# Attention mixer schedule: score products run two units ahead across head-group boundaries, one value-projection slab moved a group earlier, filler slots redistributed

A Trainium2 kernel in raw Bass, reviewed for correctness before it was run.

## The reference

~~~python
import math
import jax, jax.numpy as jnp
from jax import lax
import numpy as np
D_MODEL = 1024
BATCH = 1
SEQ = 512
DEPTH = 2
HEAD_DIM = 64
SWA_Q_HEADS = 8
SWA_KV_HEADS = 2
SWA_GROUP = SWA_Q_HEADS // SWA_KV_HEADS
SWA_WINDOW = 128
MOBA_HEADS = 8
MOBA_BLOCK = 256
MOBA_TOPK = 3
MOBA_Q_CHUNK = 128
HGRN_HEADS = 8
HGRN_DK = D_MODEL // HGRN_HEADS
HGRN_DV = D_MODEL // HGRN_HEADS
HGRN_WIDTH = HGRN_HEADS * HGRN_DK
HGRN_CHUNK = 64
D_FF = 2816
N_EVEN = (DEPTH + 1) // 2
N_ODD = DEPTH // 2
DEEPNORM_ALPHA = (2 * DEPTH) ** 0.25
DEEPNORM_BETA = (8 * DEPTH) ** -0.25
FFN_RES_WEIGHT = 0.5
LN_EPS = 1e-5
RMS_EPS = 1e-6
ATTN_SCALE = HEAD_DIM ** -0.5
SWA_Q_W = SWA_Q_HEADS * HEAD_DIM
SWA_KV_W = SWA_KV_HEADS * HEAD_DIM
MOBA_W = MOBA_HEADS * HEAD_DIM
EVEN_SPLITS = (SWA_Q_W, SWA_Q_W + SWA_KV_W, SWA_Q_W + 2 * SWA_KV_W,
               SWA_Q_W + 2 * SWA_KV_W + MOBA_W, SWA_Q_W + 2 * SWA_KV_W + 2 * MOBA_W)
EVEN_IN_WIDTH = SWA_Q_W + 2 * SWA_KV_W + 3 * MOBA_W
EVEN_OUT_WIDTH = SWA_Q_W + MOBA_W
kernel_name = "hybrid_swa_moba_hgrn2_deepnorm_macaron"
def layer_norm(x, g, b):
    xf = x.astype(jnp.float32)
    mu = jnp.mean(xf, axis=-1, keepdims=True)
    var = jnp.mean(jnp.square(xf - mu), axis=-1, keepdims=True)
    return ((xf - mu) * lax.rsqrt(var + LN_EPS) * g.astype(jnp.float32) + b.astype(jnp.float32)).astype(x.dtype)
def rms_norm(x, g):
    xf = x.astype(jnp.float32)
    return xf * lax.rsqrt(jnp.mean(jnp.square(xf), axis=-1, keepdims=True) + RMS_EPS) * g.astype(jnp.float32)
def swiglu(x, w1, w3, w2):
    return (jax.nn.silu(x @ w1) * (x @ w3)) @ w2
def alibi_slopes(n):
    return 2.0 ** (-8.0 * jnp.arange(1, n + 1, dtype=jnp.float32) / n)
def swa_sink_attention(q, k, v, sinks, slopes):
    B, S = q.shape[0], q.shape[1]
    W = SWA_WINDOW
    nb = S // W
    f32 = jnp.float32
    qb = q.reshape(B, nb, W, SWA_KV_HEADS, SWA_GROUP, HEAD_DIM).astype(f32)
    kb = k.reshape(B, nb, W, SWA_KV_HEADS, HEAD_DIM).astype(f32)
    vb = v.reshape(B, nb, W, SWA_KV_HEADS, HEAD_DIM).astype(f32)
    pad = ((0, 0), (1, 0), (0, 0), (0, 0), (0, 0))
    kk = jnp.concatenate([jnp.pad(kb, pad)[:, :-1], kb], axis=2)
    vv = jnp.concatenate([jnp.pad(vb, pad)[:, :-1], vb], axis=2)
    scores = jnp.einsum('bnqhgd,bnkhd->bnhgqk', qb, kk) * ATTN_SCALE
    qi = jnp.arange(W)[:, None]
    kj = jnp.arange(2 * W)[None, :]
    dist = qi + W - kj
    band = (dist >= 0) & (dist < W)
    not_before_start = (jnp.arange(nb)[:, None, None] > 0) | (kj[None] >= W)
    valid = band[None] & not_before_start
    logits = scores - slopes.astype(f32)[:, :, None, None] * dist.astype(f32)
    logits = jnp.where(valid[None, :, None, None], logits, -jnp.inf)
    sink = sinks.astype(f32)[None, None, :, :, None, None]
    m = jnp.maximum(jnp.max(logits, axis=-1, keepdims=True), sink)
    p = jnp.exp(logits - m)
    denom = jnp.sum(p, axis=-1, keepdims=True) + jnp.exp(sink - m)
    o = jnp.einsum('bnhgqk,bnkhd->bnqhgd', p / denom, vv)
    return o.reshape(B, S, SWA_KV_HEADS * SWA_GROUP * HEAD_DIM)
def moba_attention(q, k, v, slopes):
    B, S, H, Dh = q.shape
    f32 = jnp.float32
    Sp = -(-S // MOBA_BLOCK) * MOBA_BLOCK
    pad = ((0, 0), (0, Sp - S), (0, 0), (0, 0))
    q = jnp.pad(q, pad)
    k = jnp.pad(k, pad)
    v = jnp.pad(v, pad)
    nb = Sp // MOBA_BLOCK
    nq = Sp // MOBA_Q_CHUNK
    Q = MOBA_Q_CHUNK
    K = min(MOBA_TOPK, nb)
    qh = jnp.transpose(q, (0, 2, 1, 3)).astype(f32)
    kb = jnp.transpose(k, (0, 2, 1, 3)).astype(f32).reshape(B, H, nb, MOBA_BLOCK, Dh)
    vb = jnp.transpose(v, (0, 2, 1, 3)).astype(f32).reshape(B, H, nb, MOBA_BLOCK, Dh)
    kmean = jnp.mean(kb, axis=3)
    q_chunks = qh.reshape(B, H, nq, Q, Dh).transpose(2, 0, 1, 3, 4)
    bidx = jnp.arange(B)[:, None, None, None]
    hidx = jnp.arange(H)[None, :, None, None]
    blk_pos = jnp.arange(MOBA_BLOCK)
    slope = slopes.astype(f32)[None, :, None, None]
    def one_chunk(args):
        c, qc = args
        t = c * Q + jnp.arange(Q)
        own = (c * Q) // MOBA_BLOCK
        gate = jnp.einsum('bhqd,bhnd->bhqn', qc, kmean)
        gate = jnp.where(jnp.arange(nb) < own, gate, -jnp.inf)
        top_val, top_idx = lax.top_k(gate, K)
        sel_ok = top_val > -jnp.inf
        kg = kb[bidx, hidx, top_idx]
        vg = vb[bidx, hidx, top_idx]
        s_sel = jnp.einsum('bhqd,bhqjkd->bhqjk', qc, kg) * ATTN_SCALE
        pos_sel = top_idx[..., None] * MOBA_BLOCK + blk_pos
        d_sel = (t[None, None, :, None, None] - pos_sel).astype(f32)
        s_sel = jnp.where(sel_ok[..., None], s_sel - slope[..., None] * d_sel, -jnp.inf)
        k_own = lax.dynamic_index_in_dim(kb, own, axis=2, keepdims=False)
        v_own = lax.dynamic_index_in_dim(vb, own, axis=2, keepdims=False)
        s_own = jnp.einsum('bhqd,bhkd->bhqk', qc, k_own) * ATTN_SCALE
        d_own = t[:, None] - (own * MOBA_BLOCK + blk_pos)[None, :]
        s_own = jnp.where(d_own >= 0, s_own - slope * d_own.astype(f32), -jnp.inf)
        n_sel = K * MOBA_BLOCK
        logits = jnp.concatenate([s_sel.reshape(B, H, Q, n_sel), s_own], axis=-1)
        p = jax.nn.softmax(logits, axis=-1)
        p_sel = p[..., :n_sel].reshape(B, H, Q, K, MOBA_BLOCK)
        p_own = p[..., n_sel:]
        return (jnp.einsum('bhqjk,bhqjkd->bhqd', p_sel, vg)
                + jnp.einsum('bhqk,bhkd->bhqd', p_own, v_own))
    out = lax.map(one_chunk, (jnp.arange(nq), q_chunks))
    out = out.transpose(1, 0, 3, 2, 4).reshape(B, Sp, H * Dh)
    return out[:, :S]
def hybrid_attention(x, w_in, sinks, w_out):
    B, S, _ = x.shape
    proj = x @ w_in
    qa, ka, va, qb, kb, vb = jnp.split(proj, EVEN_SPLITS, axis=-1)
    slopes = alibi_slopes(SWA_Q_HEADS + MOBA_HEADS)
    oa = swa_sink_attention(
        qa.reshape(B, S, SWA_KV_HEADS, SWA_GROUP, HEAD_DIM),
        ka.reshape(B, S, SWA_KV_HEADS, HEAD_DIM),
        va.reshape(B, S, SWA_KV_HEADS, HEAD_DIM),
        sinks.reshape(SWA_KV_HEADS, SWA_GROUP),
        slopes[:SWA_Q_HEADS].reshape(SWA_KV_HEADS, SWA_GROUP))
    ob = moba_attention(
        qb.reshape(B, S, MOBA_HEADS, HEAD_DIM),
        kb.reshape(B, S, MOBA_HEADS, HEAD_DIM),
        vb.reshape(B, S, MOBA_HEADS, HEAD_DIM),
        slopes[SWA_Q_HEADS:])
    o = jnp.concatenate([oa, ob], axis=-1).astype(x.dtype)
    return o @ w_out
def hgrn2(x, w_in, norm_g, w_out, lb):
    B, S, _ = x.shape
    f32 = jnp.float32
    proj = x @ w_in
    q, f, i, g = jnp.split(proj, 4, axis=-1)
    ff = f.astype(f32)
    lbf = lb.astype(f32)
    log_f = jnp.logaddexp(jnp.log(lbf), jnp.log1p(-lbf) + jax.nn.log_sigmoid(ff))
    k = (1.0 - lbf) * jax.nn.sigmoid(-ff)
    q = jax.nn.silu(q.astype(f32))
    v = i.astype(f32)
    nc = S // HGRN_CHUNK
    C = HGRN_CHUNK
    def to_chunks(a, dim):
        return a.reshape(B, nc, C, HGRN_HEADS, dim).transpose(1, 0, 3, 2, 4)
    qs, ks, gs = to_chunks(q, HGRN_DK), to_chunks(k, HGRN_DK), to_chunks(log_f, HGRN_DK)
    vs = to_chunks(v, HGRN_DV)
    causal = jnp.tril(jnp.ones((C, C), dtype=bool))
    def step(state, inp):
        qc, kc, vc, gc = inp
        b = jnp.cumsum(gc, axis=2)
        o_inter = jnp.einsum('bhtk,bhkv->bhtv', qc * jnp.exp(b), state)
        diff = b[:, :, :, None, :] - b[:, :, None, :, :]
        decay = jnp.exp(jnp.where(causal[:, :, None], diff, -jnp.inf))
        a = jnp.einsum('bhtk,bhsk,bhtsk->bhts', qc, kc, decay)
        o_intra = jnp.einsum('bhts,bhsv->bhtv', a, vc)
        b_last = b[:, :, -1:, :]
        new_state = (jnp.exp(b_last[:, :, 0, :])[..., None] * state
                     + jnp.einsum('bhsk,bhsv->bhkv', kc * jnp.exp(b_last - b), vc))
        return new_state, o_inter + o_intra
    state0 = jnp.zeros((B, HGRN_HEADS, HGRN_DK, HGRN_DV), f32)
    _, o = lax.scan(step, state0, (qs, ks, vs, gs))
    o = o.transpose(1, 0, 3, 2, 4).reshape(B, S, HGRN_HEADS, HGRN_DV)
    o = rms_norm(o, norm_g).reshape(B, S, HGRN_WIDTH) * jax.nn.silu(g.astype(f32))
    return o.astype(x.dtype) @ w_out
def setup_inputs(seed: int = 0) -> dict:
    key = jax.random.key(seed)
    ks = jax.random.split(key, 13)
    f32 = jnp.float32
    def nrm(k, shape, scale):
        return jax.random.normal(k, shape, f32) * scale
    return {
        "x": nrm(ks[0], (BATCH, SEQ, D_MODEL), 1.0),
        "ffn_w1": nrm(ks[1], (DEPTH, 2, D_MODEL, D_FF), D_MODEL ** -0.5),
        "ffn_w3": nrm(ks[2], (DEPTH, 2, D_MODEL, D_FF), D_MODEL ** -0.5),
        "ffn_w2": nrm(ks[3], (DEPTH, 2, D_FF, D_MODEL), D_FF ** -0.5 * DEEPNORM_BETA),
        "ln_g": 1.0 + nrm(ks[4], (DEPTH, 3, D_MODEL), 0.02),
        "ln_b": nrm(ks[5], (DEPTH, 3, D_MODEL), 0.02),
        "attn_w_in": nrm(ks[6], (N_EVEN, D_MODEL, EVEN_IN_WIDTH), D_MODEL ** -0.5),
        "attn_sinks": nrm(ks[7], (N_EVEN, SWA_Q_HEADS), 1.0),
        "attn_w_out": nrm(ks[8], (N_EVEN, EVEN_OUT_WIDTH, D_MODEL), EVEN_OUT_WIDTH ** -0.5 * DEEPNORM_BETA),
        "hgrn_w_in": nrm(ks[9], (N_ODD, D_MODEL, 4 * HGRN_WIDTH), D_MODEL ** -0.5),
        "hgrn_norm_g": 1.0 + nrm(ks[10], (N_ODD, HGRN_DV), 0.02),
        "hgrn_w_out": nrm(ks[11], (N_ODD, HGRN_WIDTH, D_MODEL), HGRN_WIDTH ** -0.5 * DEEPNORM_BETA),
        "hgrn_lower_bounds": nrm(ks[12], (DEPTH, HGRN_WIDTH), 0.1),
    }
def reference(x, ffn_w1, ffn_w3, ffn_w2, ln_g, ln_b, attn_w_in, attn_sinks, attn_w_out,
              hgrn_w_in, hgrn_norm_g, hgrn_w_out, hgrn_lower_bounds):
    lbs = jnp.cumsum(jax.nn.softmax(hgrn_lower_bounds.astype(jnp.float32), axis=0), axis=0)
    lbs = lbs - lbs[0:1]
    for l in range(DEPTH):
        j = l // 2
        h = swiglu(x, ffn_w1[l, 0], ffn_w3[l, 0], ffn_w2[l, 0])
        x = layer_norm(DEEPNORM_ALPHA * x + FFN_RES_WEIGHT * h, ln_g[l, 0], ln_b[l, 0])
        if l % 2 == 0:
            h = hybrid_attention(x, attn_w_in[j], attn_sinks[j], attn_w_out[j])
        else:
            h = hgrn2(x, hgrn_w_in[j], hgrn_norm_g[j], hgrn_w_out[j], lbs[l])
        x = layer_norm(DEEPNORM_ALPHA * x + h, ln_g[l, 1], ln_b[l, 1])
        h = swiglu(x, ffn_w1[l, 1], ffn_w3[l, 1], ffn_w2[l, 1])
        x = layer_norm(DEEPNORM_ALPHA * x + FFN_RES_WEIGHT * h, ln_g[l, 2], ln_b[l, 2])
    return x
_drawn_inputs = setup_inputs
def setup_inputs(seed=0):
    import zlib
    import numpy as np
    out = dict(_drawn_inputs(seed))
    spreads = {}
    factors = {'attn_sinks': 8.0, 'hgrn_norm_g': 23.349, 'hgrn_lower_bounds': 8.0}
    for name, (base, spread) in spreads.items():
        noise = np.random.default_rng([zlib.crc32(name.encode()), seed]).standard_normal(out[name].shape)
        drawn = base * np.exp(spread * noise) if base else spread * noise
        out[name] = __import__('jax').numpy.asarray(drawn.astype(out[name].dtype))
    for name, factor in factors.items():
        out[name] = (out[name] * factor).astype(out[name].dtype)
    return out
~~~

## The kernel before

This version passed the check below.

Parts that the change does not touch are left out, as marked.

~~~python
import numpy as np
import concourse.bass as bass
from concourse import mybir
from contextlib import ExitStack
F32 = mybir.dt.float32
F32R = mybir.dt.float32r
I32 = mybir.dt.int32
ALU = mybir.AluOpType
ACT = mybir.ActivationFunctionType
AX = mybir.AxisListType
P = 128
D = 1024
T = 512
DFF = 2816
NT = T // P
DC = D // P
GW = 256
NG = DFF // GW
SLAB = 2048
RING = 3
HALF = D // 2
ALPHA = 4.0 ** 0.25
LN_EPS = 1e-5 / (ALPHA * ALPHA)
RMS_EPS = 1e-6
LEVELS = [1, 2, 4, 8, 16, 32, 64]
MASK_STEPS = 1 + 2 * len(LEVELS)
TABLE_STEPS = 4 * 3 + 4 * 2
BLOCKS = 18
ARENA = 15360
FREE_AT_START = 4
HD = 64
SCALE = HD ** -0.5
SLOPES = [2.0 ** (-8.0 * (i + 1) / 16) for i in range(16)]
WINDOW = 128
FAR = 1.0e30
CH = 128
PHASES = [("ffn", (0, 0), (0, 0), 0.5), ("attn", 0, (0, 1), 1.0), ("ffn", (0, 1), (0, 2), 0.5),
          ("ffn", (1, 0), (1, 0), 0.5), ("hgrn", 0, (1, 1), 1.0), ("ffn", (1, 1), (1, 2), 0.5)]
SIZES = {"ffn": (3 * NG, NG), "attn": (13, 4), "hgrn": (20, 4)}
def layout(phases):
    out, s, k = [], 0, 0
    for ph in phases:
        out.append((s, k))
        s += SIZES[ph[0]][0]
        k += SIZES[ph[0]][1]
    return out, s
HGRN_PART = {"q": 0, "f": 1, "v": 2, "g": 3}
MIXER_SLABS = {
    "attn": ([("kv", 0), ("q", 0)],
             [[("q", 1), ("kb", 2)], [("q", 2), ("down", 0)],
              [("vb", 2), ("kb", 3), ("q", 3), ("down", 1)], [("vb", 3), ("down", 2)]]),
    "hgrn": ([("f", 0), ("q", 0)],
             [[("v", 0), ("g", 0), ("f", 1), ("q", 1), ("g", 1)], [("v", 1), ("down", 0), ("f", 2), ("q", 2), ("g", 2)],
              [("v", 2), ("f", 3), ("q", 3), ("down", 1)], [("v", 3), ("g", 3), ("down", 2)]]),
}
UNITS = [0, 4, 8, 16, 24]
def mixer_slabs(kind):
    first, between = MIXER_SLABS[kind]
    return first + [x for names in between for x in names] + [("down", 3)]
def blocks_until(kind, name, group):
    slabs = mixer_slabs(kind)
    return 2 * sum(x[0] != "down" for x in slabs[:slabs.index((name, group)) + 1])
def mixer_schedule(kind):
    steps, at = [], 2
    for g in range(4):
        fill = []
        for name, _ in MIXER_SLABS[kind][1][g]:
            fill += [("quarter", at, c) for c in range(4)]
            at += 1
        own = []
        if kind == "attn":
            a, b = UNITS[g], UNITS[g + 1]
            if g == 0:
                own += [("scores", 0), ("scores", 1)]
            if g >= 2:
                steps += fill[:4]
                fill = fill[4:]
            for u in range(a, b):
                own += [("turn_probs", u)] + ([("scores", u + 2)] if u + 2 < b else []) + [None, ("values", u), None]
            if g < 3:
                own += [("scores", b), ("scores", b + 1)]
            own.append(("turn_out", g))
            tail = []
        else:
            own = [x for a in range(0 if g == 0 else 2, 8) for x in (("level", g, a), None)]
            own += [("turn_keys", g), None, ("updates", g), None]
            tail, fill = fill[-4:], fill[:-4]
        gaps, put, seen = own.count(None), 0, 0
        for step in own:
            if step is not None:
                if step[0] == "updates":
                    steps += fill[put:4]
                    put = max(put, 4)
                steps.append(step)
                continue
            seen += 1
            upto = max(put, len(fill) * seen // gaps)
            steps += fill[put:upto]
            put = upto
        if kind == "hgrn":
            steps.append(("outputs", g))
            if g < 3:
                steps.append(("level", g + 1, 0))
            steps.append(("norm", g))
            steps += tail[:2]
            if g < 3:
                steps.append(("level", g + 1, 1))
            steps += tail[2:]
            steps.append(("turn_out", g))
    return steps
SWA_UNIT = ([(0, [0]), (1, [0, 1]), (2, [1, 2]), (3, [2, 3])], P)
MOBA_UNITS = [([(0, [0]), (2, [0, 1, 2]), (1, [0, 1])], 0), ([(3, [0, 1, 2, 3])], 0)]
def attention_unit(u):
    if u < 8:
        return u, SWA_UNIT[0], SWA_UNIT[1], True
    return 8 + (u - 8) // 2, *MOBA_UNITS[u % 2], u % 2 == 1
def decay_at(m):
    return 2 * T - 4 * T // m
def two_bank_units(u):
    return min(u, 8) + (max(u - 8, 0) + 1) // 2
def build_trunk(nc, x_in, w1, w3, w2, ln_g, ln_b, aw_in, sinks, aw_out, hw_in, hnorm, hw_out, lbs_in, out,
                phases=None):
    phases = PHASES if phases is None else phases
    bases, n_slabs = layout(phases)
    ffn_index = [sum(p[0] == "ffn" for p in phases[:n]) for n in range(len(phases))]
    last_phase = len(phases) - 1
    with ExitStack() as ctx:
        def sb(name, shape, dt=F32):
            return ctx.enter_context(nc.sbuf_tensor(name, shape, dt))
        def sem(name):
            return ctx.enter_context(nc.semaphore(name))
        raw = sb("raw", [P, RING, SLAB])
        w_hi = sb("w_hi", [P, RING, SLAB], F32R)
        w_lo = sb("w_lo", [P, RING, SLAB], F32R)
        x = sb("x", [P, NT, D])
        xt_hi = sb("xt_hi", [P, DC, T], F32R)
        xt_lo = sb("xt_lo", [P, DC, T], F32R)
        lng = sb("lng", [P, D])
        lnb = sb("lnb", [P, D])
        stats = sb("stats", [P, 2, 6])
        meanvar = sb("meanvar", [P, NT, 2])
        vareps = sb("vareps", [P, NT])
        rstd = sb("rstd", [P, NT])
        neghalf = sb("neghalf", [P, 8])
        ident = sb("ident", [P, P])
        gate = sb("gate", [P, 2, T])
        hid = sb("hid", [P, 2, T])
        h_hi = sb("h_hi", [P, 2, T], F32R)
        h_lo = sb("h_lo", [P, 2, T], F32R)
        psum = ctx.enter_context(nc.psum_tensor("psum", [P, 8 * T], F32))
        bank = [psum[:, i * T:(i + 1) * T] for i in range(8)]
        arena = sb("arena", [P, ARENA])
        cursor = [0]
        def cut(*shape):
            n = int(np.prod(shape))
            part = arena[:, cursor[0]:cursor[0] + n]
            cursor[0] += n
            assert cursor[0] <= ARENA
            if len(shape) == 2:
                return part.rearrange("p (a b) -> p a b", b=shape[1])
            if len(shape) == 3:
                return part.rearrange("p (a b c) -> p a b c", b=shape[1], c=shape[2])
            return part
        q_t = cut(2, 2, T)
        k_swa = cut(2, T)
        k_moba = cut(2, 2, T)
        v_swa = cut(NT, P)
        v_moba = cut(2, NT, GW)
        dist_swa = cut(7 * P)
        dist_moba = [cut(6 * P), cut(4 * P)]
        probs = cut(3, 7 * P)
        probs_t = cut(2, 7 * P)
        att_out = cut(NT, GW)
        cursor[0] = 0
        decay = cut(2, 2, T)
        qp = cut(2, 2, T)
        ks = cut(2, 2, T)
        values = cut(2, NT, GW)
        out_gate = cut(2, NT, GW)
        block_decay = cut(2 * T)
        squares = block_decay[:, 0:2 * T].rearrange("p (a b) -> p a b", b=P)
        within = cut(2, T)
        keys_tok = cut(2, T)
        normed = keys_tok.rearrange("p h n -> p (h n)").rearrange("p (t n) -> p t n", n=GW)
        state = cut(2, 3, P)
        sig_pos, sig_neg = gate, hid
        neg_max = sb("neg_max", [P, 3, 4])
        sums = sb("sums", [P, 4, 4])
        sink_part = sb("sink_part", [P, 4, 4])
        inv_sum = sb("inv_sum", [P, 4])
        total = sb("total", [P, 4])
        sink_b = sb("sink_b", [P, 8])
        neg_sink = sb("neg_sink", [P, 8])
        norm_b = sb("norm_b", [P, P])
        lb_rows = sb("lb_rows", [16, P])
        lb_t = sb("lb_t", [P, 2, 8])
        lb_m = sb("lb_m", [P, 8])
        lb_e = sb("lb_e", [P, 2, 8])
        lb_r = sb("lb_r", [P, 8])
        lower = sb("lower", [P, 8])
        span = sb("span", [P, 8])
        pair_mask_f = hid[:, 0, 0:7 * 64].rearrange("p (a b) -> p a b", b=64)
        pair_mask = sb("pair_mask", [P, 7, 64], mybir.dt.uint8)
        mean_sq = sb("mean_sq", [P, 8])
        rms_in = sb("rms_in", [P, 8])
        rms = sb("rms", [P, 8])
        x_loaded = sem("x_loaded")
        ident_zeroed = sem("ident_zeroed")
        consts_ready = sem("consts_ready")
        raw_landed = [sem(f"raw_landed{i}") for i in range(RING)]
        hi_ready = sem("hi_ready")
        lo_ready = sem("lo_ready")
        up1_done = sem("up1_done")
        up3_done = sem("up3_done")
        gate_done = sem("gate_done")
        hid_done = sem("hid_done")
        h_hi_done = sem("h_hi_done")
        h_lo_done = sem("h_lo_done")
        y_done = sem("y_done")
        y_added = sem("y_added")
        par_loaded = [sem(f"par_loaded{i}") for i in range(2)]
        stat_done = sem("stat_done")
        var_ready = sem("var_ready")
        rstd_ready = sem("rstd_ready")
        centred = sem("centred")
        ln_done = sem("ln_done")
        turn_done = sem("turn_done")
        xt_hi_done = sem("xt_hi_done")
        xt_lo_done = sem("xt_lo_done")
        out_stored = sem("out_stored")
        small_loaded = sem("small_loaded")
        lb_turned = sem("lb_turned")
        lb_exp = sem("lb_exp")
        set_up = sem("set_up")
        masks_step = sem("masks_step")
        proj_done = sem("proj_done")
        proj_kept = sem("proj_kept")
        kv_halves = sem("kv_halves")
        kv_copied = [sem(f"kv_copied{i}") for i in range(2)]
        scores_done = sem("scores_done")
        scores_kept = sem("scores_kept")
        max_ready = sem("max_ready")
        neg_max_ready = sem("neg_max_ready")
        exp_done = sem("exp_done")
        probs_turned = sem("probs_turned")
        probs_t_act = sem("probs_t_act")
        probs_t_dve = sem("probs_t_dve")
        head_done = sem("head_done")
        head_kept = sem("head_kept")
        out_turned = sem("out_turned")
        keys_ready = sem("keys_ready")
        level_done = sem("level_done")
        level_kept = sem("level_kept")
        level_step = sem("level_step")
        gate_normed = sem("gate_normed")
        keys_turned = sem("keys_turned")
        keys_tok_ready = sem("keys_tok_ready")
        updates_done = sem("updates_done")
        states_ready = sem("states_ready")
        outputs_done = sem("outputs_done")
        squares_done = sem("squares_done")
        rms_asked = sem("rms_asked")
        rms_ready = sem("rms_ready")
        normed_ready = sem("normed_ready")
        users = []
        for n, ph in enumerate(phases):
            K0 = bases[n][1]
            if ph[0] == "ffn":
                G0 = NG * ffn_index[n]
                users += [(up1_done, 2 * G0 + 2, 2), (up3_done, 2 * G0 + 2, 2)]
                for g in range(1, NG):
                    users += [(up1_done, 2 * (G0 + g) + 2, 2), (y_done, 8 * (K0 + g), 8),
                              (up3_done, 2 * (G0 + g) + 2, 2)]
                users.append((y_done, 8 * (K0 + NG), 8))
            else:
                first_block = BLOCKS * sum(p[0] != "ffn" for p in phases[:n])
                blocks = 0
                for name, g in mixer_slabs(ph[0]):
                    if name == "down":
                        users.append((y_done, 8 * (K0 + g + 1), 8))
                    else:
                        blocks += 2
                        users.append((proj_done, first_block + blocks, 2))
        LAST_BANKS = bank[4:8] + bank[0:4]
        mixers_before = [sum(p[0] != "ffn" for p in phases[:n]) for n in range(len(phases))]
# ... lines 286 to 293 left out
        def _(sp):
# ... lines 295 to 315 left out
            for n, (kind, wi, ln, _w) in enumerate(phases):
# ... lines 317 to 334 left out
                else:
                    for s, (name, g) in enumerate(mixer_slabs(kind)):
                        if s == RING:
                            load_params(n)
                        if kind == "attn":
                            swa, moba = 8 * HD, 8 * HD + 4 * HD
                            col = {"q": g * GW if g < 2 else moba + (g - 2) * GW, "kv": swa,
                                   "kb": moba + 512 + (g - 2) * GW, "vb": moba + 1024 + (g - 2) * GW}
                            src = down_slab(aw_out[0], g) if name == "down" else \
                                aw_in[0][:, col[name]:col[name] + GW].rearrange("(c p) n -> p c n", p=P)
                        else:
                            src = down_slab(hw_out[0], g) if name == "down" else \
                                hw_in[0][:, HGRN_PART[name] * D + g * GW:HGRN_PART[name] * D + (g + 1) * GW]\
                                .rearrange("(c p) n -> p c n", p=P)
# ... lines 349 to 354 left out
        def _(pool):
# ... lines 356 to 399 left out
            for n, (kind, wi, ln, _w) in enumerate(phases):
# ... lines 401 to 411 left out
                else:
# ... lines 413 to 418 left out
                    for at, step in enumerate(plan):
                        if step[0] == "quarter" and step[2] == 3 and s0 + step[1] + RING < n_slabs:
                            if any(x[0] == "outputs" for x in plan[at + 1:at + 3]):
                                held_back.append(s0 + step[1] + RING)
                            else:
                                low(s0 + step[1] + RING)
# ... lines 425 to 441 left out
        def _(act):
# ... lines 443 to 479 left out
            def keep_block(kind, slabs, s, j, block):
# ... lines 481 to 489 left out
                elif name == "kv":
                    op = act.activation(v_swa, src.rearrange("p (t n) -> p t n", n=P), ACT.Copy)
                elif name == "kb":
                    op = act.activation(k_moba[:, g % 2, j, :], src, ACT.Copy)
                elif name == "vb":
                    op = act.activation(v_moba[:, g % 2, 2 * j:2 * j + 2, :], two_tiles, ACT.Copy)
                elif name == "f":
# ... lines 497 to 504 left out
                else:
                    op = act.activation(values[:, g % 2, 2 * j:2 * j + 2, :], two_tiles, ACT.Copy)
                op.then_inc(proj_kept, 1)
                if name == "kv" and j == 0:
# ... lines 509 to 534 left out
            for n, (kind, wi, ln, _w) in enumerate(phases):
# ... lines 536 to 555 left out
                else:
# ... lines 557 to 563 left out
                    for step in plan:
                        if step[0] == "quarter":
                            name = slabs[step[1]][0]
                            if name != "down" and step[2] % 2 == 1:
                                keep_block(kind, slabs, step[1], step[2] // 2, block)
                                block += 1
                            if step[2] == 3 and s0 + step[1] + RING < n_slabs:
                                high(s0 + step[1] + RING)
                        elif step[0] == "scores":
                            exponentials(step[1])
                        elif step[0] == "turn_probs":
                            probs_first_bank(step[1])
                        elif step[0] == "turn_keys":
# ... lines 577 to 579 left out
                        elif step[0] == "outputs":
                            for b in range(2):
                                act.wait_ge(outputs_done, 2 * step[1] + b + 1)
                                act.activation(squares[:, 4 * b:4 * b + 4, :],
                                               bank[4 + b].rearrange("p (a n) -> p a n", n=P),
                                               ACT.Square).then_inc(squares_done, 1)
                        elif step[0] == "turn_out":
                            turned_out_high(outs + 2 * step[1], K0 + step[1])
                if n < last_phase:
                    turn_all_high(n + 1, bases[n + 1][0] + 2)
        @block.vector
        def _(dve):
# ... lines 592 to 783 left out
            for n, (kind, wi, ln, weight) in enumerate(phases):
# ... lines 785 to 795 left out
                else:
# ... lines 797 to 804 left out
                    for step in plan:
                        if step[0] == "quarter":
                            name, g = slabs[step[1]]
                            if name == "down":
                                add_piece(K0 + g, 2 * step[2], weight, banks)
                                add_piece(K0 + g, 2 * step[2] + 1, weight, banks)
                            if name == "f" and step[2] % 2 == 1:
                                decays_and_keys(g, step[2] // 2, block_base[n])
                        elif step[0] == "scores":
                            logits(step[1])
                        elif step[0] == "turn_probs":
                            probs_second_bank(step[1])
                        elif step[0] == "values":
                            keep_head(step[1])
                        elif step[0] == "level":
# ... lines 820 to 824 left out
                        elif step[0] == "norm":
                            norm_outputs(step[1])
                        elif step[0] == "turn_out":
                            for j in range(2):
                                dve.wait_ge(h_hi_done, 2 * (K0 + step[1]) + j + 1)
# ... lines 830 to 833 left out
        def _(pe):
# ... lines 835 to 861 left out
            def begin(n, first_two):
                K = bases[n][1]
# ... lines 864 to 878 left out
                first_two(1, 1)
            def down(s, K, banks, i=None):
                for t in range(NT):
                    down_quarter(s, K, t, banks, i)
# ... lines 883 to 926 left out
            def projected(s, name, quarter, block):
# ... lines 928 to 933 left out
                out_ = bank[j]
                token_major = name in ("v", "g", "vb")
                if not token_major:
                    for c in range(4 * half, 4 * half + 4):
# ... lines 938 to 942 left out
                if half == 1:
                    mm.then_inc(proj_done, 1)
            def scores(u, blocks_needed):
                head, tiles, col, _ = attention_unit(u)
                g = head // 4
# ... lines 948 to 961 left out
                mm.then_inc(scores_done, 1)
            def turn_probs(u, K):
                blocks = sum(len(keys) for _, keys in attention_unit(u)[1])
                pe.wait_ge(exp_done, u + 1)
# ... lines 966 to 1017 left out
            def updates(g, blocks_needed):
                pe.wait_ge(keys_tok_ready, 2 * g + 2)
                pe.wait_ge(proj_kept, blocks_needed)
                for h in range(2):
                    for c in range(3):
                        mm = pe.matmul(bank[2 + h][:, c * P:(c + 1) * P], keys_tok[:, h, c * P:(c + 1) * P],
                                       values[:, g % 2, c, h * P:(h + 1) * P], start=True, stop=True)
                mm.then_inc(updates_done, 1)
            def outputs(g):
                pe.wait_ge(states_ready, g + 1)
                for c in range(4):
                    for h in range(2):
                        out_ = bank[4 + c // 2][:, (c % 2) * GW + h * P:(c % 2) * GW + (h + 1) * P]
                        chunk = slice(c * P, (c + 1) * P)
                        mm = pe.matmul(out_, within[:, h, chunk], values[:, g % 2, c, h * P:(h + 1) * P],
                                       start=True, stop=c == 0)
                        if c:
                            mm = pe.matmul(out_, qp[:, g % 2, h, chunk], state[:, h, c - 1, :], start=False, stop=True)
                    if c % 2:
                        mm.then_inc(outputs_done, 1)
            def turn_out(src):
                for j in range(2):
                    for t in range(NT):
# ... lines 1041 to 1045 left out
            for n, (kind, wi, ln, _w) in enumerate(phases):
                s0, K0 = bases[n]
                if kind == "ffn":
                    G0 = NG * ffn_index[n]
                    begin(n, ffn_first_two(s0))
                    with pe.Fori(0, NG - 1) as i:
                        up(s0 + 2, G0 + 1, up1_done, gate_done, 0, i)
                        down(s0 + 3, K0, bank[4:8], i)
                        up(s0 + 4, G0 + 1, up3_done, hid_done, 2, i)
                    down(s0 + 3 * NG - 1, K0 + NG - 1, LAST_BANKS)
                else:
                    slabs, plan = mixer_slabs(kind), mixer_schedule(kind)
# ... lines 1058 to 1061 left out
                    for step in plan:
                        what, g = step[0], step[1]
                        if what == "quarter":
                            name, group = slabs[step[1]]
                            if name == "down":
                                if step[2] == 0 and kind == "attn":
                                    pe.wait_ge(proj_kept, block)
                                down_quarter(s0 + step[1], K0 + group, step[2], banks)
                            else:
                                if kind == "attn" and step[2] == 0:
                                    downs = sum(x[0] == "down" for x in slabs[:step[1]])
                                    pe.wait_ge(y_added, 8 * (K0 + downs) + FREE_AT_START)
                                projected(s0 + step[1], name, step[2], block)
                                block += step[2] % 2
                        elif what == "scores":
                            group = attention_unit(step[1])[0] // 4
                            scores(step[1], first + blocks_until(kind, "q", group))
                        elif what == "turn_probs":
                            turn_probs(step[1], K0 + attention_unit(step[1])[0] // 4)
                        elif what == "values":
                            group = attention_unit(step[1])[0] // 4
                            weigh_values(step[1], first + (blocks_until(kind, "vb", group) if group > 1 else 2))
                        elif what == "level":
                            level_products(g, step[2], first + blocks_until(kind, "q", g))
# ... lines 1086 to 1093 left out
                        elif kind == "attn":
                            pe.wait_ge(head_kept, 4 * g + 4)
                            pe.wait_ge(probs_t_act, UNITS[g + 1])
                            pe.wait_ge(probs_t_dve, two_bank_units(UNITS[g + 1]))
                            turn_out(att_out)
                        else:
                            pe.wait_ge(normed_ready, g + 1)
                            turn_out(normed)
                    for t in range(NT):
                        down_quarter(s0 + len(slabs) - 1, K0 + 3, t, LAST_BANKS)
_INS = ["x", "ffn_w1", "ffn_w3", "ffn_w2", "ln_g", "ln_b", "attn_w_in", "attn_sinks", "attn_w_out",
        "hgrn_w_in", "hgrn_norm_g", "hgrn_w_out", "hgrn_lower_bounds"]
def kernel(**inputs):
# ... lines 1107 to 1110 left out
    for name in _INS:
        a = np.ascontiguousarray(inputs[name])
        arrays[f"in_{name}"] = a
        args.append(nc.dram_tensor(f"in_{name}", a.shape, mybir.dt.from_np(a.dtype), kind="ExternalInput").ap())
    args.append(nc.dram_tensor("out_x", (1, T, D), F32, kind="ExternalOutput").ap())
# ... lines 1116 to 1118 left out
~~~

## The change

The change keeps the attention pipeline full where one group of heads gives way to the next. `("scores", u + 2)` is now issued after `("turn_probs", u)` for every unit up to the last, instead of stopping at the group's end and issuing two scores together before `turn_out`. To make the inputs available in time, the `("vb", 2)` slab moves into group 1, so only group 3 still needs its value projection up front. An extra filler slot after `turn_out` lets projection or down-projection matmuls cover the evacuation of the turned outputs.

~~~diff
--- before.py
+++ after.py
@@ -46,10 +46,10 @@
     return out, s
 HGRN_PART = {"q": 0, "f": 1, "v": 2, "g": 3}
 MIXER_SLABS = {
     "attn": ([("kv", 0), ("q", 0)],
-             [[("q", 1), ("kb", 2)], [("q", 2), ("down", 0)],
-              [("vb", 2), ("kb", 3), ("q", 3), ("down", 1)], [("vb", 3), ("down", 2)]]),
+             [[("q", 1), ("kb", 2)], [("q", 2), ("down", 0), ("vb", 2)],
+              [("kb", 3), ("q", 3), ("down", 1)], [("vb", 3), ("down", 2)]]),
     "hgrn": ([("f", 0), ("q", 0)],
              [[("v", 0), ("g", 0), ("f", 1), ("q", 1), ("g", 1)], [("v", 1), ("down", 0), ("f", 2), ("q", 2), ("g", 2)],
               [("v", 2), ("f", 3), ("q", 3), ("down", 1)], [("v", 3), ("g", 3), ("down", 2)]]),
 }
@@ -71,16 +71,16 @@
         if kind == "attn":
             a, b = UNITS[g], UNITS[g + 1]
             if g == 0:
                 own += [("scores", 0), ("scores", 1)]
-            if g >= 2:
+            if g == 3:
                 steps += fill[:4]
                 fill = fill[4:]
             for u in range(a, b):
-                own += [("turn_probs", u)] + ([("scores", u + 2)] if u + 2 < b else []) + [None, ("values", u), None]
+                own += [("turn_probs", u)] + ([("scores", u + 2)] if u + 2 < UNITS[4] else []) + [None, ("values", u), None]
+            own.append(("turn_out", g))
             if g < 3:
-                own += [("scores", b), ("scores", b + 1)]
-            own.append(("turn_out", g))
+                own.append(None)
             tail = []
         else:
             own = [x for a in range(0 if g == 0 else 2, 8) for x in (("level", g, a), None)]
             own += [("turn_keys", g), None, ("updates", g), None]
~~~

## The check

The check is the build for the chip, then a run in the instruction-level simulator with its race detector on. The run must end, and the outputs must be finite and agree with the reference within bounds. The ways it can end:

A. it passes
B. a data race: two accesses to the same memory (SBUF, PSUM or DRAM) that nothing orders, a PSUM bank conflict among them
C. a semaphore race: a wait that different increments can meet, or an increment or clear that is not ordered with a wait and can change what the wait sees
D. deadlock or hang: instructions wait on each other for ever, whether the build finds the cycle, the simulator stops, or the run times out
E. NaN or inf turns up in an output or on the way
F. wrong values: finite, but they differ from the reference by more than the check allows
G. a read of memory that was never written or still holds another tile's data, or an access out of bounds
H. the build refuses the kernel: no space, an operand or instruction that the hardware rules do not allow, or a check of the builder such as low-precision accumulation
I. the chip stops the program with an error

## The review, before the run

All compute engines walk the list from `mixer_schedule`, and the tensor engine executes it in order. A step that waits on work placed later in its own list therefore never finishes. The main question is whether each early `scores` comes after the projection quarters it needs.

**Group 0, the riskiest place.**
- `fill` is q1 (4 quarters) and kb2 (4 quarters), so `len(fill)` is 8.
- `own` is s0, s1, then per unit `turn_probs`, `scores u+2`, None, `values`, None, then `turn_out`, None. The trailing `own.append(None)` makes `gaps` 9 where it was 8.
- `scores(4)` follows `turn_probs(2)`, when four Nones have passed. `upto = max(put, len(fill) * seen // gaps)` gives 8*4//9 = 3.
- Only quarters 0, 1 and 2 of q1 are ahead of `scores(4)`. Quarter 3 comes at seen = 5 (40//9 = 4), behind it.

`scores(4)` is head 4, group 1, and is called with `first + blocks_until(kind, "q", group)`. The slabs up to q1 are kv, q0 and q1, so this is `first + 6`. A block counts only after its second half (`if half == 1: mm.then_inc(proj_done, 1)`). kv and q0 give four blocks and q1 quarters 0–1 give a fifth. The sixth needs quarter 3, queued on the same engine behind the waiting `scores(4)`.

ScalarE cannot help. Its `keep_block` for that block also comes after `exponentials(4)` in the plan, and needs the `proj_done` that is missing. If `scores` waits on `proj_kept` for `blocks_needed`, as `updates` visibly does, `proj_kept` stops at `first + 5` and everything stalls. With 8 gaps the quotient would have been exactly 4.

The wait itself is in lines left out. A finer wait, one block for heads 4 and 5, would pass at five. The argument passed covers both blocks, so that is unlikely.

**Group 1.** 12 quarters, 9 gaps. `scores(8)` comes at seen = 4, with 48//9 = 5 quarters out, so q2 is complete. kb2 finished in group 0. Safe.

**Group 2.** 12 quarters, 17 gaps. `scores(16)` comes at seen = 12, with 144//17 = 8 out, so kb3 and q3 are just complete. Safe, with no margin.

**vb2 move.** All 12 fill quarters of group 1 are out by its last None. `values(8)` in group 2 waits for `blocks_until(kind, "vb", 2)`, 12 blocks, all issued earlier. `v_moba[:, 0]` has no earlier reader in this phase. vb3 still goes out first through `if g == 3`. Safe.

**Down quarter after `turn_out(2)`.** At seen = 16, 192//17 = 11 quarters are out, so the last quarter of down 1 follows `turn_out(2)`. That quarter still reads the old `h_hi`/`h_lo`. ScalarE's rewrite must wait for `y_done` of down 1. The tensor engine is not held by that evacuation before the next None, so this should not cycle. The guard is out of sight.

**Buffers.**
- `q_t` alternates by group. q2 replaces q0 after scores 0–3, and q3 replaces q1 after scores 4–7.
- The order `turn_probs u`, `scores u+2` is the steady state already used inside groups, so the three `probs` slots and the score banks see no new distance.
- `turn_out(att_out)` keeps its `head_kept`, `probs_t_act` and `probs_t_dve` waits.

**Ring and counts.** `users`, the loader and `blocks_until` all derive from `mixer_slabs`, so slab order stays consistent. Before vb2, `pe.wait_ge(y_added, 8 * (K0 + downs) + FREE_AT_START)` counts down 0, whose additions precede it on VectorE.

No shape, dtype or arithmetic changes.

Least trusted: `scores(4)` against q1's fourth quarter under `8 * 4 // 9`.

Chances: A 8%, B 3%, C 1%, D 84%, E 0.5%, F 2%, G 1%, H 0.3%, I 0.2%.

Forecast: D

## The result

The version deadlocked.

~~~text
DeadlockException: Deadlock detected!
simulate(): machine quiescent with 62 timeline(s) still parked — deadlock:
  core 0 I-121: parked on SemWait { wait: SyncWait { sync_type: semaphore, id: 107, ant_name: Some("lo_ready"), wait_mode: sem_ge_imm, wait_value: Some(39), wait_reg: None }, receive_overhead_ns: 0 }
  core 0 I-1818: parked on SemWait { wait: SyncWait { sync_type: semaphore, id: 137, ant_name: Some("scores_done"), wait_mode: sem_ge_imm, wait_value: Some(5), wait_reg: None }, receive_overhead_ns: 11 }
  core 0 I-3998: parked on DeviceAcquire { device: Engine { engine: PE, component: WAIT_STAGE }, role: OTHER, parts: DeviceParts { mask: 65535, mode: 0 } }
  core 0 I-3998: parked on SemWait { wait: SyncWait { sync_type: semaphore, id: 133, ant_name: Some("proj_kept"), wait_mode: sem_ge_imm, wait_value: Some(6), wait_reg: None }, receive_overhead_ns: 29 }
  core 0 I-3999: parked on DeviceAcquire { device: Engine { engine: PE, component: WAIT_STAGE }, role: OTHER, parts: DeviceParts { mask: 65535, mode: 0 } }
  core 0 I-4000: parked on DeviceAcquire { device: Engine { engine: PE, component: WAIT_STAGE }, role: OTHER, parts: DeviceParts { mask: 65535, mode: 0 } }
  core 0 I-4001: parked on DeviceAcquire { device: Engine { engine: PE, component: WAIT_STAGE }, role: OTHER, parts: DeviceParts { mask: 65535, mode: 0 } }
  core 0 I-4002: parked on DeviceAcquire { device: Engine { engine: PE, component: WAIT_STAGE }, role: OTHER, parts: DeviceParts { mask: 65535, mode: 0 } }
  core 0 I-4003: parked on DeviceAcquire { device: Engine { engine: PE, component: WAIT_STAGE }, role: OTHER, parts: DeviceParts { mask: 65535, mode: 0 } }
  core 0 I-4004: parked on DeviceAcquire { device: Engine { engine: PE, component: WAIT_STAGE }, role: OTHER, parts: DeviceParts { mask: 65535, mode: 0 } }
  core 0 I-4005: parked on DeviceAcquire { device: Engine { engine: PE, component: WAIT_STAGE }, role: OTHER, parts: DeviceParts { mask: 65535, mode: 0 } }
  core 0 I-4011: parked on DeviceAcquire { device: Engine { engine: PE, component: ISSUE_QUEUE }, role: OTHER, parts: DeviceParts { mask: 65535, mode: 0 } }
  core 0 I-4011: parked on DeviceAcquire { device: Engine { engine: PE, component: WAIT_STAGE },
~~~

## The repair

A later version passed the same check. Against the failing version:

~~~diff
--- before.py
+++ after.py
@@ -54,49 +54,58 @@
               [("v", 2), ("f", 3), ("q", 3), ("down", 1)], [("v", 3), ("g", 3), ("down", 2)]]),
 }
 UNITS = [0, 4, 8, 16, 24]
 def mixer_slabs(kind):
     first, between = MIXER_SLABS[kind]
     return first + [x for names in between for x in names] + [("down", 3)]
 def blocks_until(kind, name, group):
     slabs = mixer_slabs(kind)
     return 2 * sum(x[0] != "down" for x in slabs[:slabs.index((name, group)) + 1])
+def needs(kind, step):
+    what, at = step[0], step[1]
+    if what == "updates":
+        return "v", at
+    if what == "turn_out":
+        return "down", at - 1
+    if what == "scores":
+        return "q", attention_unit(at)[0] // 4
+    if what == "values":
+        return "vb", attention_unit(at)[0] // 4
+    return None
 def mixer_schedule(kind):
-    steps, at = [], 2
+    steps, at, names = [], 2, mixer_slabs(kind)
     for g in range(4):
         fill = []
-        for name, _ in MIXER_SLABS[kind][1][g]:
+        for _ in MIXER_SLABS[kind][1][g]:
             fill += [("quarter", at, c) for c in range(4)]
             at += 1
         own = []
         if kind == "attn":
             a, b = UNITS[g], UNITS[g + 1]
             if g == 0:
                 own += [("scores", 0), ("scores", 1)]
-            if g == 3:
-                steps += fill[:4]
-                fill = fill[4:]
             for u in range(a, b):
                 own += [("turn_probs", u)] + ([("scores", u + 2)] if u + 2 < UNITS[4] else []) + [None, ("values", u), None]
             own.append(("turn_out", g))
             if g < 3:
                 own.append(None)
             tail = []
         else:
             own = [x for a in range(0 if g == 0 else 2, 8) for x in (("level", g, a), None)]
             own += [("turn_keys", g), None, ("updates", g), None]
             tail, fill = fill[-4:], fill[:-4]
         gaps, put, seen = own.count(None), 0, 0
         for step in own:
             if step is not None:
-                if step[0] == "updates":
-                    steps += fill[put:4]
-                    put = max(put, 4)
+                last = ("quarter", names.index(needs(kind, step)), 3) if needs(kind, step) in names else None
+                if last in fill:
+                    steps += fill[put:fill.index(last) + 1]
+                    put = max(put, fill.index(last) + 1)
                 steps.append(step)
                 continue
             seen += 1
             upto = max(put, len(fill) * seen // gaps)
             steps += fill[put:upto]
             put = upto
         if kind == "hgrn":
             steps.append(("outputs", g))
             if g < 3:
~~~

## Which parts matter

Each of these was run through the same check:

- only the part of the repair at lines 63 to 67 (from `def mixer_schedule(kind):`) of the failing version: deadlocked, as before
- only the part of the repair at lines 75 to 77 (from `if g == 3:`) of the failing version: deadlocked, as before
- the repair without its part at lines 75 to 77 (from `if g == 3:`) of the failing version: passed the check
- the repair without its part at lines 91 to 93 (from `if step[0] == "updates":`) of the failing version: deadlocked, as before

## Why

The fault is a wait placed ahead of the matmuls it depends on, both on the tensor engine. Two edits in `mixer_schedule` combine to cause it. `if u + 2 < UNITS[4]` lets `("scores", 4)` be issued straight after `("turn_probs", 2)` in group 0. `own.append(None)` raises that group's `gaps` from 8 to 9.

The filler of group 0 is the four quarters of `("q", 1)`, then the four of `("kb", 2)`, so `len(fill)` is 8. With `upto = max(put, len(fill) * seen // gaps)`, the Nones release 8//9 = 0, 16//9 = 1, 24//9 = 2, 32//9 = 3 and 40//9 = 4 quarters in total. Four Nones precede `scores(4)`, two for each of units 0 and 1. The order is therefore quarters 0, 1 and 2 of q1, with other steps between them, then `turn_probs(2)`, `scores(4)`, and only then quarter 3 of q1.

`scores(4)` is head 4, group 1, and is called with `first + blocks_until(kind, "q", group)`. The slabs kv, q0 and q1 make that `first + 6`. ScalarE's `keep_block` raises `proj_kept` once a block, at its second half, so kv and q0 give four and quarters 0 and 1 of q1 a fifth. The sixth needs quarter 3, which is behind the waiter on the same engine.

The tool shows this. I-3998 is parked on `proj_kept` at 6, and the listed tensor-engine instructions after it are parked on the engine's wait stage or issue queue. The 6 matches `first` = 0 for the first mixer.

The other two waits fit. `scores_done` at 5 is the fifth score product, `scores(4)`. `lo_ready` at 39 fits slab 38 if each slab adds one: `low(s0 + step[1] + RING)` is 33 + 2 + 3 = 38, issued at q1's quarter 3. The code of those two waiters is left out, so this is inference.

Before the change, `scores(4)` and `scores(5)` stood after all eight Nones of group 0, when all eight quarters were out.

The cure is the block that replaces `if step[0] == "updates":`. For each step it finds the last quarter the step needs, and if that is still in `fill` it issues the filler through it. For `scores(4)`, `needs` gives `("q", 1)`, `last` is `("quarter", 2, 3)` at index 3, and `steps += fill[put:fill.index(last) + 1]` puts that quarter first. This makes the wait satisfiable; it does not hide it.

The runs agree. Without this block the repair deadlocks. The part that adds `needs` and `names` deadlocks alone, since nothing there calls `needs`, but the block depends on it.

Removing `if g == 3:` has nothing to do with the fault: alone it deadlocks, and the repair without it passes. With the lines kept, vb3 simply goes out first. With them removed, the `"vb"` rule places it before `values(16)`.

For `updates` the new rule gives the same placement as the old `fill[put:4]`, since the `v` slab comes first in each group's filler.

Not settled: whether the `turn_out` rule is needed. In the failing version the last quarter of `("down", 1)` falls after `turn_out(2)` (12*16//17 = 11), and no run tests that alone. Dropping only the trailing None would give 8*4//8 = 4, exactly enough for `scores(4)`; not run.

## On a chip

It would hang on a chip too, because the only matmuls that can bring `proj_kept` to 6 are queued behind the instruction that waits for it. The Trainium skill's page "TensorE: Matmul & The Clock Gate" says matmuls stay in program order and only weight loads are pulled ahead, and "Debugging Trainium Hangs" lists unsatisfiable semaphore waits as a cause of hangs; no chip run is shown.

## The review in hindsight

The review named the fault, its place and its letter. The deciding step was to expand the integer division for `scores(4)`, a step that had moved: "`upto = max(put, len(fill) * seen // gaps)` gives 8*4//9 = 3". It set that against the six blocks `scores(4)` asks for and noted that the sixth block's last quarter sits "queued on the same engine behind the waiting `scores(4)`".

Most of the body of `scores`, its waits included, is left out. The review inferred a wait on `proj_kept` from `updates`, which takes the same kind of argument, and said that a finer wait would have passed at five. The tool's `proj_kept` at 6 bears the inference out.

It did the same division for groups 1 and 2 and found `scores(8)` and `scores(16)` covered. No run contradicts that, though the failing version stopped before either group could be reached. Its doubt about the down quarter after `turn_out(2)` is likewise untested, and was marked as resting on a guard out of sight.

Nothing in the runs shows a flaw in the reasoning.

## What to carry to other kernels

When a schedule spreads filler work by a rounded quotient, recompute the quotient at every step that consumes the filler after any change to the number of gaps or to a step's position. Here, with the consumer moved up to the fourth gap, one extra gap made the quotient 8*4//9 = 3 where 8*4//8 would have been 4, and the consumer landed one quarter ahead of its producer on the same in-order engine. A schedule that issues filler up to each step's stated need does not depend on that rounding for the needs it states, and that was the part of the repair without which the kernel still deadlocked.
